# Four-stage network block: mixer, gated feed-forward, attention layer and scan layer

A Trainium2 kernel in Tile, and a series of changes to it. Each change is traced through the code, then its result is given.

The kernel sends 256 tokens of width 2048 through four stages, `mixer`, `ffn`, `even` and `odd`, with matrix products built from high and low float32r parts. `ws` and `ts` stream weight tiles through TensorE into `acc` banks and call `self.tick()` after each pair of row tiles, so a product over 16 row tiles makes 8 ticks. `spread` queues a list of small work items at `len(items) / ticks` items per tick, which places vector, scalar, DMA and small matmul work between the products, and `flush` issues whatever remains of a list. In `odd`, `k_post` writes blocks to DRAM in `md`, `inverse` turns them into `xd32`, and the scan units of `slots()` read those through `load_inverses`. Dependencies and slot waits are derived from the order in which the code issues reads and writes, so the order of the queued items decides what each read sees.

## The inputs

The reference program's inputs, by name, type and shape:

~~~text
x: float32 [1, 256, 2048]
mix_pre_g: float32 [1, 2048]
mix_post_g: float32 [1, 2048]
w_in: float32 [1, 2048, 9216]
rpb: float32 [1, 8, 15, 31]
w_attn_o: float32 [1, 1024, 2048]
w_dw: float32 [1, 31, 1024]
b_dw: float32 [1, 1024]
conv_ln_g: float32 [1, 1024]
conv_ln_b: float32 [1, 1024]
w_conv_o: float32 [1, 1024, 2048]
w_out: float32 [1, 2048, 2048]
ffn_pre_g: float32 [1, 2048]
ffn_post_g: float32 [1, 2048]
w_gate_up: float32 [1, 2048, 11264]
w_down: float32 [1, 5632, 2048]
ev_w_in_2: float32 [1, 2048, 6144]
ev_w_pool_2: float32 [1, 4, 256, 256]
ev_pool_scale_2: float32 [1, 1024]
ev_w_out_2: float32 [1, 2048, 2048]
od_mu_2: float32 [1, 6, 2048]
od_w_r_2: float32 [1, 2048, 2048]
od_w_k_2: float32 [1, 2048, 2048]
od_w_v_2: float32 [1, 2048, 2048]
od_w_g_2: float32 [1, 2048, 2048]
od_w0_2: float32 [1, 2048]
od_w1_2: float32 [1, 2048, 96]
od_w2_2: float32 [1, 96, 2048]
od_a0_2: float32 [1, 2048]
od_a1_2: float32 [1, 2048, 96]
od_a2_2: float32 [1, 96, 2048]
od_k_k_2: float32 [1, 2048]
od_k_a_2: float32 [1, 2048]
od_r_k_2: float32 [1, 32, 64]
od_gn_w_2: float32 [1, 2048]
od_gn_b_2: float32 [1, 2048]
od_w_o_2: float32 [1, 2048, 2048]
ln_g_2: float32 [2, 2048]
ln_b_2: float32 [2, 2048]
~~~

## The kernel

This version passes the check below. Parts that the changes do not touch are left out, as marked.

~~~python
import math
from collections import deque
from contextlib import ExitStack
import concourse.bass as bass
import concourse.tile as tile
from concourse import mybir
F32 = mybir.dt.float32
F32R = mybir.dt.float32r
AF = mybir.ActivationFunctionType
ALU = mybir.AluOpType
AX = mybir.AxisListType
P = 128
T = 256
D = 2048
KT = D // P
DFF = 5632
FT = DFF // P
NH = 8
NEG = -1.0e30
ALPHA = 4.0 ** 0.25
DECAY = math.exp(-0.5)
VECS = [("mix_pre_g", "mix_pre_g", 16), ("ffn_pre_g", "ffn_pre_g", 16), ("b_dw", "b_dw", 8),
# ... lines 23 to 26 left out
VCOL = {}
for _name, _, _n in VECS:
    VCOL[_name] = sum(n for m, _, n in VECS if m in VCOL)
class Mega:
    def __init__(self, ctx, tc, a, out):
        self.ctx, self.tc, self.nc, self.a, self.out = ctx, tc, tc.nc, a, out
        self.bg, self.loads, self.ready = [], deque(), deque()
        self.cp = ctx.enter_context(tc.tile_pool(name="const", bufs=1))
        self.wp = ctx.enter_context(tc.tile_pool(name="wts", bufs=1))
        self.split_pool, self.depth = (self.wp, 4), 3
        self.xp = ctx.enter_context(tc.tile_pool(name="ring", bufs=16))
        self.sp = ctx.enter_context(tc.tile_pool(name="small", bufs=2))
        self.c1 = ExitStack()
        self.sp1 = self.c1.enter_context(tc.tile_pool(name="small1", bufs=1))
        self.pacc = ctx.enter_context(tc.tile_pool(name="pacc", bufs=4, space=bass.MemoryType.PSUM))
        self.paux = ctx.enter_context(tc.tile_pool(name="paux", bufs=4, space=bass.MemoryType.PSUM))
    def acc(self):
        return self.pacc.tile([P, 512], F32, tag="acc", name="acc")
    def aux(self):
        return self.paux.tile([P, 512], F32, tag="aux", name="aux")
    def xk(self):
        return self.xp.tile([P, 2, T], F32R, tag="xk", name="xk")
    def split(self, t, src, p=P):
        self.nc.scalar.activation(out=t[:p, 0], in_=src, func=AF.Copy)
        self.nc.vector.tensor_tensor(out=t[:p, 1], in0=src, in1=t[:p, 0].bitcast(F32), op=ALU.subtract)
    def tick(self):
        with self.tc.issue_after(self.paced.ins):
            for q in list(self.bg):
# ... lines 55 to 58 left out
                if not q[0]:
                    self.bg.remove(q)
    def spread(self, items, ticks):
        q = [deque(items), len(items) / max(1, ticks), 0.999]
        self.bg.append(q)
        return q
    def ahead(self, make, first, wait, n=KT, fetch=None):
        X = [make(k) for k in range(first)]
        items = [lambda: None] * (2 * wait) + self.fetching(lambda k: X.append(make(k)), first, n, fetch)
        self.spread(items, len(items) / 2)
        return X
    def fetching(self, make, first, n, fetch):
        def go(k):
            def run():
                for i in range(k if k == first else k + 2, min(k + 3, n)):
                    if fetch:
                        fetch(i)
                if k >= first:
                    make(k)
            return run
        return [go(k) for k in range(first, n)]
    def flush(self, q):
        while q[0]:
            q[0].popleft()()
        if q in self.bg:
            self.bg.remove(q)
    def plan(self, *products):
        for name, col0, k0, k1, by_head in products:
            W = self.a[name][0]
            if name == "ev_w_pool_2":
                src = W.rearrange("g (k p) d -> p (g k) d", p=P)[:, k0:k1]
                self.loads.append(((name, col0, k0), [(slice(0, P), src)], 4, 256))
                continue
            for k in range(k0, k1, 2):
                src = W[k * P:k * P + 2 * P, col0:col0 + 512]
                parts = [(slice(0, P), src.rearrange("(k p) n -> p k n", p=P))] if not by_head else [
                    (slice(64 * b, 64 * b + 64), src[b * P:b * P + P].rearrange("(h r) n -> r h n", h=2))
                    for b in range(2)]
                self.loads.append(((name, col0, k), parts, 2, 512))
    def next_w(self, *key):
        while self.loads and len(self.ready) < self.depth:
            k, *args = self.loads.popleft()
            self.ready.append((k, self.split_w(*args)))
        k, w = self.ready.popleft()
        assert k == key, (k, key)
        return w
    def split_w(self, parts, kch, n):
        nc = self.nc
        wp, bufs = self.split_pool
        raw = self.wp.tile([P, kch, n], F32, tag="wraw", name="wraw", bufs=4)
        for rows, src in parts:
            nc.sync.dma_start(out=raw[rows], in_=src)
        wh = wp.tile([P, kch, n], F32R, tag="wh", name="wh", bufs=bufs)
        wl = wp.tile([P, kch, n], F32R, tag="wl", name="wl", bufs=bufs)
# ... lines 113 to 115 left out
    def ws(self, W, col0, X, evac):
        nc = self.nc
        kt = self.a[W].shape[1] // P
        ps = [self.acc() for _ in range(4)]
        for k0 in range(0, kt, 2):
            wh, wl = self.next_w(W, col0, k0)
            for n in range(4):
                c = slice(n * P, n * P + P)
                o = ps[n][:, :T]
                for kk in range(2):
                    k = k0 + kk
                    x = X[k]
                    nc.tensor.matmul(o, wh[:, kk, c], x[:, 0], start=k == 0, stop=False)
                    nc.tensor.matmul(o, wh[:, kk, c], x[:, 1], start=False, stop=False)
                    nc.tensor.matmul(o, wl[:, kk, c], x[:, 0], start=False, stop=k == kt - 1)
                if k0 + 2 == kt:
                    evac(n, o)
            self.tick()
    def ts(self, W, col0, X, evac, tiles=None):
        nc = self.nc
        k1, k2 = tiles or (0, self.a[W].shape[1] // P)
        ps = [self.acc() for _ in range(2)]
        for k0 in range(k1, k2, 2):
            wh, wl = self.next_w(W, col0, k0)
            for t in range(2):
                c = slice(t * P, t * P + P)
                for kk in range(2):
                    k = k0 + kk
                    x = X[k - k1]
                    nc.tensor.matmul(ps[t], x[:, 0, c], wh[:, kk], start=k == k1, stop=False)
                    nc.tensor.matmul(ps[t], x[:, 0, c], wl[:, kk], start=False, stop=False)
                    nc.tensor.matmul(ps[t], x[:, 1, c], wh[:, kk], start=False, stop=k == k2 - 1)
                if k0 + 2 == k2:
                    evac(t, ps[t])
            self.tick()
    def rpow(self, src, n, scale, eps):
        nc = self.nc
        r = self.sp.tile([P, 8], F32, tag="rpow", name="rpow", bufs=4)
# ... lines 154 to 156 left out
    def tok_bcast(self, r, tag, pool=None):
        nc = self.nc
        ps = self.aux()
        for t in range(2):
            dg = self.sp1.tile([P, P], F32, tag="diag", name="diag", bufs=2)
            nc.vector.tensor_scalar(out=dg, in0=self.ident, scalar1=r[:, t:t + 1], scalar2=None, op0=ALU.mult)
            nc.tensor.matmul(ps[:, t * P:t * P + P], self.ones, dg, start=True, stop=True)
        b = (pool or self.sp1).tile([P, T], F32, tag=tag, name=tag, bufs=1)
        nc.scalar.activation(out=b, in_=ps[:, :T], func=AF.Copy)
        return b
    def ssq_parts(self):
        return self.sp.tile([P, 2, 4], F32, tag="ssq", name="ssq", bufs=4)
    def square_sum(self, src, dst):
        junk = self.sp1.tile([P, 512], F32, tag="junk", name="junk", bufs=1)
        self.nc.scalar.activation(out=junk, in_=src, func=AF.Square, accum_out=dst)
    def ssq_total(self, parts):
        s = self.sp.tile([P, 2], F32, tag="ssqt", name="ssqt")
        self.nc.vector.tensor_reduce(out=s, in_=parts, axis=AX.X, op=ALU.add)
        return s
# ... lines 176 to 180 left out
    def row_bc(self, vec, c0, n=512):
        t = self.sp.tile([P, 512], F32, tag="rowbc", name="rowbc", bufs=2)
        self.nc.scalar.dma_start(out=t[:, :n], in_=vec[:, c0:c0 + n].broadcast_to((P, n)))
        return t
    def constants(self):
        nc, cp, a = self.nc, self.cp, self.a
        self.ident = cp.tile([P, P], F32, name="ident")
# ... lines 188 to 190 left out
        self.ones = cp.tile([P, P], F32, name="ones")
        nc.gpsimd.memset(self.ones, 1.0)
        self.mhalf = cp.tile([P, 16], F32, name="mhalf")
# ... lines 194 to 196 left out
        self.vec = cp.tile([P, nblk * P], F32, name="vec")
        st = self.sp1.tile([P, nblk, P], F32, name="vst")
# ... lines 199 to 204 left out
    def v1(self, name, i):
        c = VCOL[name] + i
        return self.vec[:, c:c + 1]
    def load_x(self):
        self.h = self.cp.tile([P, 2, D], F32, name="h")
# ... lines 210 to 229 left out
            def evac(t, ps):
                self.square_sum(ps, parts[:, t, c:c + 1])
                o = alloc(t, c)
                nc.vector.tensor_tensor(out=o, in0=ps, in1=g, op=ALU.mult)
                fg[(t, c)] = o
            return evac
        return start
    def residual_rms(self, parts, fg, gain):
# ... lines 238 to 240 left out
        X = []
# ... lines 242 to 253 left out
    def mixer(self):
        nc, a = self.nc, self.a
        ctx = ExitStack()
        pp = ctx.enter_context(self.tc.tile_pool(name="mix", bufs=1))
        W = "w_in"
        def slab(shape, dt=F32):
            return pp.tile(shape, dt, tag="slab", name="slab", bufs=6)
        parts = self.ssq_parts()
        X = []
# ... lines 263 to 269 left out
        zp = pp.tile([P, 8, T + 30], F32, name="zp")
# ... lines 271 to 273 left out
        def ev_ca(n, ps):
            t = pp.tile([P, T], F32, tag="ca", name="ca", bufs=4)
            nc.vector.tensor_tensor(out=t, in0=ps, in1=rbc, op=ALU.mult)
            ca[n] = t
        def ev_cb(i):
            def evac(n, ps):
                t = pp.tile([P, T], F32, tag="cb", name="cb", bufs=2)
                nc.vector.tensor_tensor(out=t, in0=ps, in1=rbc, op=ALU.mult)
                nc.scalar.activation(out=t, in_=t, func=AF.Sigmoid)
                nc.vector.tensor_tensor(out=zp[:, 4 * i + n, 15:15 + T], in0=ca[n], in1=t, op=ALU.mult)
# ... lines 284 to 289 left out
            def go():
                src = zp[:, n, j:j + T]
                if j == 0:
                    nc.vector.tensor_scalar(out=zc[:, n], in0=src, scalar1=self.v1("w_dw", n),
                                            scalar2=self.v1("b_dw", n), op0=ALU.mult, op1=ALU.add)
                else:
                    nc.vector.scalar_tensor_tensor(out=zc[:, n], in0=src, scalar=self.v1("w_dw", j * 8 + n),
                                                   in1=zc[:, n], op0=ALU.mult, op1=ALU.add)
            return go
        taps = self.spread([tap(n, j) for n in range(8) for j in range(31)], 48 + 32 + 16 + 12)
        q, k, v = slab([P, NH, T]), slab([P, NH, T]), slab([P, 2, 1024])
        def ev_to(dst, i):
            def evac(n, ps):
                nc.vector.tensor_tensor(out=dst[:, 4 * i + n], in0=ps, in1=rbc, op=ALU.mult)
            return evac
# ... lines 305 to 309 left out
            def ev_v(t, ps, c=c):
                nc.vector.tensor_scalar(out=v[:, t, c * 512:c * 512 + 512], in0=ps, scalar1=r[:, t:t + 1],
                                        scalar2=None, op0=ALU.mult)
            self.ts(W, 2048 + 512 * c, X, ev_v)
        dp = ctx.enter_context(self.tc.tile_pool(name="rep", bufs=1, space=bass.MemoryType.DRAM))
        rep = dp.tile([NH * 15, 64 * 31], F32, name="rep")
        rt = pp.tile([NH * 15, 31], F32, name="rt")
# ... lines 317 to 322 left out
        def head(h):
            st = {}
            def s0():
                t2 = pp.tile([P, 6, 64], F32, tag="t2", name="t2", bufs=3)
# ... lines 327 to 337 left out
            def s1():
# ... lines 339 to 342 left out
                s = pp.tile([P, 2, T], F32, tag="s", name="s", bufs=2)
# ... lines 344 to 348 left out
                m = pp.tile([P, 2], F32, tag="m", name="m", bufs=2)
                nc.vector.tensor_reduce(out=m, in_=s, axis=AX.X, op=ALU.max)
                nc.vector.tensor_scalar(out=m, in0=m, scalar1=-1.0, scalar2=None, op0=ALU.mult)
                sm = pp.tile([P, 2], F32, tag="sm", name="sm", bufs=2)
# ... lines 353 to 360 left out
            def s2():
# ... lines 362 to 367 left out
                pt = pp.tile([P, 2, T], F32, tag="pt", name="pt", bufs=2)
# ... lines 369 to 374 left out
        ga = pp.tile([P, KT, T], F32, name="ga")
# ... lines 376 to 382 left out
        def conv_mean():
# ... lines 384 to 386 left out
            mn = pp.tile([P, T], F32, name="cmean")
# ... lines 388 to 390 left out
        def conv_var():
            pv = self.aux()
            sqs = []
            for n in range(8):
                sq = pp.tile([P, T], F32, tag="ca", name="sq", bufs=4)
                nc.scalar.activation(out=sq, in_=zc[:, n], func=AF.Square)
                nc.tensor.matmul(pv[:, :T], self.ones, sq, start=n == 0, stop=n == 7)
            row = pp.tile([1, T], F32, name="cvrow")
# ... lines 399 to 402 left out
            vs = pp.tile([P, 2], F32, name="cvar")
# ... lines 404 to 406 left out
        def conv_out(n):
            def go():
                t = pp.tile([P, T], F32, tag="cb", name="cz", bufs=2)
                nc.vector.tensor_tensor(out=zc[:, n], in0=zc[:, n], in1=cst["r"], op=ALU.mult)
                nc.vector.tensor_scalar(out=zc[:, n], in0=zc[:, n], scalar1=self.v1("conv_ln_g", n),
                                        scalar2=self.v1("conv_ln_b", n), op0=ALU.mult, op1=ALU.add)
                nc.scalar.activation(out=t, in_=zc[:, n], func=AF.Sigmoid)
                nc.vector.tensor_tensor(out=t, in0=t, in1=zc[:, n], op=ALU.mult)
                self.split(Xc[n], t)
# ... lines 416 to 418 left out
            def ev_a(n, ps, i=i):
                nc.vector.tensor_tensor(out=ga[:, 4 * i + n], in0=ps, in1=ga[:, 4 * i + n], op=ALU.mult)
# ... lines 421 to 434 left out
        M = []
# ... lines 436 to 446 left out
        fgs = pp.tile([P, 2, D], F32, tag="ga", name="fgs")
# ... lines 448 to 453 left out
    def ffn(self, X, parts):
        nc, a = self.nc, self.a
        ctx = ExitStack()
        pp = ctx.enter_context(self.tc.tile_pool(name="ffn", bufs=1))
        W = "w_gate_up"
        r = self.rpow(self.ssq_total(parts), 2, 1.0 / D, 1e-6)
        rbc = self.tok_bcast(r, "rbc")
        F = []
        for i in range(DFF // 512):
            gt = {}
            def ev_g(n, ps, gt=gt):
                t = pp.tile([P, T], F32, tag="gate", name="gate", bufs=5)
# ... lines 466 to 469 left out
            def ev_u(n, ps, gt=gt):
                t = gt[n]
                nc.vector.tensor_tensor(out=t, in0=ps, in1=t, op=ALU.mult)
                f = pp.tile([P, 2, T], F32R, tag="f", name="f", bufs=FT)
# ... lines 474 to 478 left out
        start = self.post_norm_evac(a["ffn_post_g"], parts, fg,
                                    lambda t, c: self.xp.tile([P, 512], F32, tag="xk", name="fg"))
        for c in range(4):
            self.ts("w_down", 512 * c, F, start(c))
        X, _ = self.residual_rms(parts, fg, None)
# ... lines 484 to 487 left out
        def evac(t, ps):
            s = slice(c * 512, c * 512 + 512)
            nc.vector.scalar_tensor_tensor(out=self.h[:, t, s], in0=self.h[:, t, s], scalar=ALPHA, in1=ps,
                                           op0=ALU.mult, op1=ALU.add)
            nc.vector.bn_stats(out=stats[:, t, c], in_=self.h[:, t, s])
        return evac
    def deepnorm_stats(self, stats):
        nc = self.nc
        mv = self.sp.tile([P, 2, 2], F32, tag="mv", name="mv")
        for t in range(2):
            nc.vector.bn_aggr(out=mv[:, t], in_=stats[:, t])
        vs = self.sp.tile([P, 2], F32, tag="mvv", name="mvv")
        nc.vector.tensor_copy(vs, mv[:, :, 1])
        r = self.rpow(vs, 2, 1.0, 1e-5)
        return mv, r
    def even(self, X):
        nc, a = self.nc, self.a
        ctx = ExitStack()
        pp = ctx.enter_context(self.tc.tile_pool(name="even", bufs=1))
        W = "ev_w_in_2"
        scale = 128.0 ** -0.5
        tri = pp.tile([P, P], F32, name="tri")
        nc.gpsimd.affine_select(out=tri, in_=self.ones, pattern=[[-1, P]], channel_multiplier=1, base=0,
                                compare_op=ALU.is_ge, fill=0.0)
        icnt = pp.tile([P, 4, T], F32, name="icnt")
        nc.scalar.dma_start(out=icnt.rearrange("p a b -> p (a b)"), in_=a["inv_count"].broadcast_to((P, 4 * T)))
        last = {}
        q = pp.tile([P, NH, T], F32, name="q")
        k = pp.tile([P, NH, T], F32, name="k")
        v = pp.tile([P, 2, 1024], F32, name="v")
        up = pp.tile([P, 8, 16 + T], F32, name="up")
        nc.gpsimd.memset(up[:, :, 0:16], 0.0)
        def ev_to(dst, i):
            def evac(n, ps):
                nc.scalar.activation(out=dst[:, 4 * i + n], in_=ps, func=AF.Copy)
# ... lines 523 to 528 left out
            def ev_v(t, ps, c=c):
                last["v"] = nc.scalar.activation(out=v[:, t, c * 512:c * 512 + 512], in_=ps, func=AF.Copy)
            self.ts(W, 2048 + 512 * c, X, ev_v)
        oa = pp.tile([P, NH, T], F32, name="oa")
        ob = pp.tile([P, NH, T], F32, name="ob")
        def head(h):
            st = {}
            def s1():
# ... lines 537 to 539 left out
                z = pp.tile([P, 384], F32, tag="z", name="z", bufs=3)
                nc.scalar.activation(out=z, in_=ps[:, :384], func=AF.Copy, scale=scale)
                e = pp.tile([P, 384], F32, tag="e", name="e", bufs=3)
# ... lines 543 to 572 left out
        def pool_group(g):
            st = {}
            def sums():
                cur = up[:, 2 * g:2 * g + 2]
                for lv in range(g + 1):
                    sh = 1 << lv
                    nxt = pp.tile([P, 2, 16 + T], F32, tag="win", name="win", bufs=4)
# ... lines 580 to 584 left out
            def means():
                for n in range(2):
                    d = pp.tile([P, T], F32, tag="pd", name="pd", bufs=2)
                    nc.vector.tensor_tensor(out=d, in0=st["sum"][:, n, 16:], in1=icnt[:, g], op=ALU.mult)
                    nc.vector.tensor_tensor(out=d, in0=d, in1=up[:, 2 * g + n, 16:], op=ALU.subtract)
                    x = pp.tile([P, 2, T], F32R, tag="evm", name="xpool", bufs=8)
# ... lines 591 to 599 left out
            def ev_u(n, ps, i=i):
                nc.scalar.activation(out=up[:, 4 * i + n, 16:16 + T], in_=ps, func=AF.Copy)
            self.ws(W, 4096 + 512 * i, X, ev_u)
            self.spread(sum((pool_group(2 * i + g) for g in range(2)), ()), 7 + 7 * i)
        M = [None] * KT
        gsb = pp.tile([P, NH, T], F32, name="gsb")
# ... lines 606 to 627 left out
        for i in range(2):
            def ev_ga(n, ps, i=i):
                t = pp.tile([P, T], F32, tag="gt", name="gt", bufs=2)
                nc.scalar.activation(out=t, in_=ps, func=AF.Silu)
                nc.vector.tensor_tensor(out=t, in0=t, in1=oa[:, 4 * i + n], op=ALU.mult)
                x = pp.tile([P, 2, T], F32R, tag="evm", name="evm", bufs=8)
# ... lines 634 to 640 left out
        stats = self.sp.tile([P, 2, 4, 6], F32, tag="stats", name="stats", bufs=1)
# ... lines 642 to 645 left out
    def layer_norm_h(self, mv, r, c):
        s = slice(c * 512, c * 512 + 512)
        for t in range(2):
            self.nc.vector.tensor_scalar(out=self.h[:, t, s], in0=self.h[:, t, s], scalar1=mv[:, t, 0:1],
                                         scalar2=r[:, t:t + 1], op0=ALU.subtract, op1=ALU.mult)
    def affine_h(self, layer, c, engines):
        nc = self.nc
        g = self.row_bc(self.a["ln_g_2"][layer:layer + 1], c * 512)
        b = self.row_bc(self.a["ln_b_2"][layer:layer + 1], c * 512)
        s = slice(c * 512, c * 512 + 512)
        for t in range(2):
            e = engines[t]
            e.tensor_tensor(out=self.h[:, t, s], in0=self.h[:, t, s], in1=g, op=ALU.mult)
            e.tensor_tensor(out=self.h[:, t, s], in0=self.h[:, t, s], in1=b, op=ALU.add)
    def odd(self, stats):
        nc, a = self.nc, self.a
        ctx = ExitStack()
        pp = ctx.enter_context(self.tc.tile_pool(name="odd", bufs=1))
        dp = ctx.enter_context(self.tc.tile_pool(name="spill", bufs=1, space=bass.MemoryType.DRAM))
        NG, CH = 4, 64
        HALF = (slice(0, 64), slice(64, 128))
        dma = nc.scalar.dma_start
        def g8(shape, name):
            return pp.tile(shape, F32, tag="g8", name=name, bufs=4)
        xf = pp.tile([P, KT, T + 1], F32, tag="xg", name="xf")
        nc.gpsimd.memset(xf[:, :, 0:1], 0.0)
        if stats is not None:
            mv, r = self.deepnorm_stats(stats)
        xd = dp.tile([P, KT, T + 1], F32, name="xd")
        hd = dp.tile([P, 4, 2, 512], F32, name="hd")
        def mix_tile(i, k, x, src=None, dx=None):
            d = pp.tile([P, T], F32, tag="mixd", name="mixd", bufs=2)
            src = xf[:, k] if src is None else src
            if dx is None:
                dx = d
                nc.gpsimd.tensor_tensor(out=d, in0=src[:, 0:T], in1=src[:, 1:], op=ALU.subtract)
            nc.vector.scalar_tensor_tensor(out=d, in0=dx, scalar=self.v1("mu", i * KT + k), in1=src[:, 1:],
                                           op0=ALU.mult, op1=ALU.add)
            self.split(x, d)
            return x
        def mix(i):
            return self.ahead(lambda k: mix_tile(i, k, self.xk()), 0, 3)
        def first_tile(k):
            if stats is not None and k % 4 == 0:
                self.layer_norm_h(mv, r, k // 4)
            ps = self.transpose_fm(self.h, k)
            if stats is None:
                nc.scalar.activation(out=xf[:, k, 1:], in_=ps, func=AF.Copy)
            else:
                nc.scalar.activation(out=xf[:, k, 1:], in_=ps, func=AF.Identity, scale=self.v1("ln_g", k),
                                     bias=self.v1("ln_b", k))
            nc.gpsimd.tensor_tensor(out=dx[:, k], in0=xf[:, k, 0:T], in1=xf[:, k, 1:], op=ALU.subtract)
            return mix_tile(0, k, self.xk(), dx=dx[:, k])
        def const(name, shape):
            return pp.tile(shape, F32, name=name)
        def sel(t, pattern, mult, base, op):
            nc.gpsimd.affine_select(out=t, in_=t, pattern=pattern, channel_multiplier=mult, base=base,
                                    compare_op=op, fill=0.0)
        lctx = ExitStack()
        lp = lctx.enter_context(self.tc.tile_pool(name="lora", bufs=1))
        dx = lp.tile([P, KT, T], F32, name="dx")
        X = self.ahead(first_tile, 6, 0)
# ... lines 708 to 711 left out
        reset = lp.tile([P, 4, CH + 1], F32, name="reset")
# ... lines 713 to 723 left out
        rd = [dp.tile([P, 1024], F32, name=f"rd{j}") for j in range(NG)]
        def ev_w(n, ps):
            sg = lp.tile([P, 4, CH + 1], F32, tag="sg", name="sg", bufs=2)
# ... lines 727 to 733 left out
        def ev_a(n, ps):
            nc.scalar.activation(out=aa[n // 8][:, n % 8], in_=ps, func=AF.Sigmoid, bias=self.v1("a0", n))
        def lora(i, w1, w2, func, evac):
# ... lines 737 to 739 left out
            def view(t, i):
                return t.rearrange("p (k n) -> p k n", n=96) if i < 2 else t[:96, :pieces[i].shape[1]]
            def fetch(i):
                def go():
                    st["raw"] = raw = lp.tile([P, 768], F32, tag="lw", name="lw", bufs=1)
                    nc.sync.dma_start(out=view(raw, i), in_=pieces[i])
                return go
            def divide(i):
                def go():
                    wh = lp.tile([P, 768], F32R, tag="lh", name="lh", bufs=2)
                    wl = lp.tile([P, 768], F32R, tag="ll", name="ll", bufs=2)
                    raw, wh, wl = (view(t, i) for t in (st["raw"], wh, wl))
                    nc.scalar.activation(out=wh, in_=raw, func=AF.Copy)
                    nc.vector.tensor_tensor(out=wl, in0=raw, in1=wh.bitcast(F32), op=ALU.subtract)
                    st["w", i] = wh, wl
                return go
            def prep(k):
                def go():
                    st[k] = mix_tile(i, k, lp.tile([P, 2, T], F32R, tag="lm", name="lm", bufs=3), dx=dx[:, k])
                return go
            def first(k):
                def go():
                    if k == 0:
                        st["ps"] = self.aux()[:96, :T]
                    (wh, wl), x, ps = st["w", k // 8], st[k], st["ps"]
                    nc.tensor.matmul(ps, wh[:, k % 8], x[:, 0], start=k == 0, stop=False)
                    nc.tensor.matmul(ps, wh[:, k % 8], x[:, 1], start=False, stop=False)
                    nc.tensor.matmul(ps, wl[:, k % 8], x[:, 0], start=False, stop=k == KT - 1)
                return go
            def middle():
                lt = lp.tile([P, T], F32, tag="lt", name="lt", bufs=1)
                nc.scalar.activation(out=lt[:96], in_=st["ps"], func=func)
                st["x"] = lp.tile([P, 2, T], F32R, tag="lx", name="lx", bufs=1)
                self.split(st["x"], lt[:96], 96)
            def second(n):
                def go():
                    (wh, wl), x = st["w", 2 + n // 6], st["x"]
                    c = slice(n % 6 * P, n % 6 * P + P)
                    o = self.aux()[:, :T]
                    nc.tensor.matmul(o, wh[:, c], x[:96, 0], start=True, stop=False)
                    nc.tensor.matmul(o, wh[:, c], x[:96, 1], start=False, stop=False)
                    nc.tensor.matmul(o, wl[:, c], x[:96, 0], start=False, stop=True)
                    evac(n, o)
                return go
            out = [divide(0), fetch(1), prep(0), prep(1)]
            for k in range(KT):
                out += [first(k)] + ([prep(k + 2)] if k + 2 < KT else [])
                out += {4: [divide(1), fetch(2)], 12: [divide(2), fetch(3)]}.get(k, [])
            out += [middle]
            for n in range(KT):
                out += [second(n)] + {1: [divide(3), fetch(4)], 7: [divide(4)]}.get(n, [])
            return fetch(0), out
        get_w, lora_w = lora(1, a["od_w1_2"][0], a["od_w2_2"][0], AF.Tanh, ev_w)
        get_a, lora_a = lora(4, a["od_a1_2"][0], a["od_a2_2"][0], AF.Copy, ev_a)
        get_w()
        q = self.spread(lora_w[:-6] + [get_a] + lora_w[-6:] + lora_a, 30)
        for j in range(NG):
            def ev_r(n, ps, j=j):
                rr = lp.tile([P, T], F32, tag="rr", name="rr", bufs=3)
                nc.scalar.activation(out=rr, in_=ps, func=AF.Copy)
                nc.sync.dma_start(out=rd[j][:, n * T:n * T + T], in_=rr)
            if j == 1:
                self.spread([lambda c=c: nc.sync.dma_start(out=xd[:, 2 * c:2 * c + 2], in_=xf[:, 2 * c:2 * c + 2])
                             for c in range(8)], 16)
                if stats is not None:
                    self.spread([lambda c=c: self.affine_h(0, c, (nc.gpsimd, nc.gpsimd)) for c in range(4)], 14)
            if j == 3:
                self.spread([lambda c=c: nc.sync.dma_start(out=hd[:, c], in_=self.h[:, :, c * 512:c * 512 + 512])
                             for c in range(4)], 12)
                Xk = mix(2)
            self.ws("od_w_r_2", 512 * j, X, ev_r)
        self.flush(q)
        lctx.close()
        spill = [dp.tile([P, 2, 2, 2, 4, 2, CH], F32, name=f"spill{j}") for j in range(NG)]
        vd = dp.tile([T, D], F32, name="vd")
        md = [dp.tile([2, 2, 2, 16, 32, 32], F32, name=f"md{s}") for s in range(2)]
        xd32 = [dp.tile([2, 2, 2, 16, 32, 32], F32, name=f"xi{s}") for s in range(2)]
        kctx = ExitStack()
        kp = kctx.enter_context(self.tc.tile_pool(name="proj", bufs=1))
        def w4(name):
            return kp.tile([P, 4, 4, CH + 1], F32, tag="w4", name=name, bufs=9)
        def t4(name):
            return w4(name).rearrange("p a b c -> p (a b c)")[:, :1024]
        v64 = lambda t: t.rearrange("p (n s) -> p n s", s=CH)
        v44 = lambda t: t.rearrange("p (n c s) -> p n c s", n=4, c=4)
        def store(j, role, t, src):
            for cp in range(2):
                nc.sync.dma_start(out=spill[j][:, cp, role, t], in_=v44(src)[:, :, 2 * cp:2 * cp + 2, :])
        def k_post(j, kr, kk):
            st = {}
            csg = cs[j // 2][:, 4 * (j % 2):4 * (j % 2) + 4]
            ag = aa[j // 2][:, 4 * (j % 2):4 * (j % 2) + 4].rearrange("p n t -> p (n t)")
            def norm():
                st["rn"] = sq = t4("sq")
                nc.scalar.activation(out=sq, in_=kk, func=AF.Square)
                ps = self.aux()
                for t in range(2):
# ... lines 837 to 840 left out
                rs = self.sp.tile([P, 16], F32, tag="rs", name="rs", bufs=2)
# ... lines 842 to 883 left out
            def row_k2():
                nc.vector.tensor_tensor(out=kr, in0=kr, in1=st["ei"], op=ALU.mult)
                store(j, 1, 1, kr)
            def blocks(cp):
                def go():
                    ps = self.aux().rearrange("p (u s) -> p u s", u=8)
                    for h2, hs in enumerate(HALF):
                        for u in range(8):
                            i = u % 4 * 4 + 2 * cp + u // 4
                            nc.tensor.matmul(ps[hs, u], v64(kk)[hs, i], v64(st["at"])[hs, i], start=True, stop=True)
                    mt = kp.tile([P, 8, CH], F32, tag="mt", name="mt", bufs=2)
                    nc.vector.tensor_tensor(out=mt, in0=ps, in1=gmask[:, 0, 0:CH].unsqueeze(1).broadcast_to((P, 8, CH)),
                                            op=ALU.mult)
                    for h2 in range(2):
                        for b in range(2):
                            nc.sync.dma_start(
                                out=md[j // 2][j % 2, h2, b, cp * 8:cp * 8 + 8].rearrange("u s t -> s u t"),
                                in_=mt[h2 * 64 + b * 32:h2 * 64 + b * 32 + 32, :, b * 32:b * 32 + 32])
# ... lines 902 to 905 left out
        for j in range(NG):
            kr, kk = t4("kr"), t4("kk")
            def ev_k(n, ps, i, kr=kr, kk=kk):
                c = slice(n * T, n * T + T)
                nc.scalar.activation(out=kr[:, c], in_=ps, func=AF.Copy)
                nc.scalar.activation(out=kk[:, c], in_=ps, func=AF.Copy, scale=self.v1("k_k", i + n))
            if j == 3:
                Xv = mix(3)
            self.ws("od_w_k_2", 512 * j, Xk, lambda n, ps, j=j: ev_k(n, ps, 4 * j))
            if q:
                self.flush(q)
            q = self.spread(k_post(j, kr, kk), 7 if j < 3 else 15)
        vall = self.h
        def inverse(s):
            st = {}
            def load():
                st["t"] = t = pp.tile([P, 3, 32, 32], F32, tag="xg", name="inv32")
                nc.sync.dma_start(out=t[:, 0], in_=md[s].rearrange("g h b u s t -> (g h b u) s t"))
                nc.gpsimd.memset(t[:, 1], 0.0)
                diag = t[:, 1].rearrange("p s t -> p (s t)")[:, 0:1024:33]
                nc.gpsimd.memset(diag, 1.0)
            def column(i):
                def go():
                    m, x, w = (st["t"][:, n] for n in range(3))
                    n = 31 - i
                    w = w.rearrange("p s t -> p (s t)")[:, :n * (i + 1)].rearrange("p (s j) -> p s j", s=n)
                    nc.vector.tensor_tensor(out=w, in0=m[:, i, i + 1:].unsqueeze(2).broadcast_to((P, n, i + 1)),
                                            in1=x[:, i:i + 1, 0:i + 1].broadcast_to((P, n, i + 1)), op=ALU.mult)
                    nc.vector.tensor_tensor(out=x[:, i + 1:, 0:i + 1], in0=x[:, i + 1:, 0:i + 1], in1=w, op=ALU.add)
                return go
            def store():
                nc.sync.dma_start(out=xd32[s].rearrange("g h b u s t -> (g h b u) s t"), in_=st["t"][:, 1])
            return [load] + [column(i) for i in range(31)] + [store]
        def product_v(j):
            def ev_v(t, ps):
                c = slice(j * 512, j * 512 + 512)
                nc.scalar.activation(out=vall[:, t, c], in_=ps, func=AF.Copy)
                nc.sync.dma_start(out=vd[t * P:t * P + P, c], in_=vall[:, t, c])
            self.ts("od_w_v_2", 512 * j, Xv, ev_v)
        product_v(0)
        iq = self.spread(inverse(0), 13)
        product_v(1)
        self.flush(q)
        kctx.close()
        sctx = ExitStack()
        rp = sctx.enter_context(self.tc.tile_pool(name="scan", bufs=1))
        gnw = rp.tile([P, KT, CH], F32, name="gnw")
        gnb = rp.tile([P, KT, CH], F32, name="gnb")
        for h2 in range(2):
            for t, n in ((gnw, "gn_w"), (gnb, "gn_b")):
                r0 = VCOL[n]
                nc.sync.dma_start(out=t[HALF[1 - h2]], in_=a["vecs"][r0:r0 + KT, HALF[h2]].unsqueeze(0)
                                  .broadcast_to((64, KT, CH)))
        xn = [rp.tile([P, KT, CH], F32, name=f"xn{i}") for i in range(2)]
        for t in xn:
            nc.gpsimd.memset(t, 0.0)
        ov = self.h.rearrange("p t (n s) -> p (t n) s", s=CH)
        def r4(tag, name, shape=(4, CH), bufs=4):
            return rp.tile([P, *shape], F32, tag=tag, name=name, bufs=bufs)
        def bank(n=CH):
            return self.aux()[:, :4 * n].rearrange("p (u s) -> p u s", s=n)
        def bc4(x):
            return x.unsqueeze(2).broadcast_to((P, 4, CH))
        PAIRS = [(h2, HALF[h2], HALF[1 - h2], p) for h2 in range(2) for p in range(4)]
        state = [None] * NG
        def load_inverses(j):
            for h2 in range(2):
                for b in range(2):
                    o = h2 * 64 + b * 32
                    nc.sync.dma_start(out=xn[j % 2][o:o + 32, :, b * 32:b * 32 + 32],
                                      in_=xd32[j // 2][j % 2, h2, b].rearrange("u s t -> s u t"))
        def unit(j, c):
            st = {}
            col = (slice(0, 64), slice(64, 128))
            def load():
                w = g8([P, 2048], "unit")
                st["ar"] = w[:, 0:512].rearrange("p (n s) -> p n s", n=4)
                st["bk"] = w[:, 512:1024].rearrange("p (n s) -> p n s", n=4)
                st["G"] = w[:, 1024:].rearrange("p (h n s) -> p h n s", h=2, n=4)
                d = w[:, 0:1024].rearrange("p (tn s) -> p tn s", s=P)
                for h2, hs in enumerate(HALF):
                    for role in range(2):
                        nc.sync.dma_start(
                            out=d[hs, :, col[h2 ^ role]],
                            in_=spill[j][hs, c // 2, role].rearrange("p t n c s -> p (t n) c s")[:, :, c % 2])
                st["Z"] = r4("Z", "Z", (2, 4, CH))
                for h2 in range(2):
                    nc.sync.dma_start(
                        out=st["Z"][HALF[1 - h2], h2],
                        in_=vd[c * CH:c * CH + CH, j * 512:j * 512 + 512].rearrange(
                            "t (n h s) -> t h n s", n=4, h=2)[:, h2])
# ... lines 997 to 1008 left out
            def pre():
                G, Z = st["G"], st["Z"]
                X = xn[j % 2][:, 4 * c:4 * c + 4]
# ... lines 1012 to 1026 left out
            def join():
# ... lines 1028 to 1038 left out
                b = self.sp.tile([P, 4], F32, tag="bonus", name="bonus", bufs=3)
# ... lines 1040 to 1044 left out
            def seq_s():
                S = state[j]
# ... lines 1047 to 1052 left out
            def seq_u():
                Z = st["Z"]
# ... lines 1055 to 1065 left out
            def seq_o():
                S, Z = state[j], st["Z"]
# ... lines 1068 to 1084 left out
            def norm():
                O = st["O"]
                m = self.sp.tile([P, 4], F32, tag="gm", name="gm", bufs=3)
                nc.vector.tensor_reduce(out=m, in_=O, axis=AX.X, op=ALU.add)
                nc.gpsimd.tensor_scalar(out=m, in0=m, scalar1=1.0 / CH, scalar2=None, op0=ALU.mult)
                nc.vector.tensor_tensor(out=O, in0=O, in1=bc4(m), op=ALU.subtract)
                st["sq"] = r4("sq", "sq", bufs=2)
                nc.scalar.activation(out=st["sq"], in_=O, func=AF.Square)
            def norm2():
                O = st["O"]
                v = self.sp.tile([P, 4], F32, tag="gv", name="gv", bufs=3)
                nc.vector.tensor_reduce(out=v, in_=st["sq"], axis=AX.X, op=ALU.add)
                r = self.rpow(v, 4, 1.0 / CH, 64e-5)
                nc.vector.tensor_tensor(out=O, in0=O, in1=gnw[:, 4 * j:4 * j + 4], op=ALU.mult)
                nc.vector.tensor_tensor(out=O, in0=O, in1=bc4(r[:, :4]), op=ALU.mult)
                nc.gpsimd.tensor_tensor(out=O, in0=O, in1=st["vb"], op=ALU.add)
            return load, gram, pre, join, seq_s, seq_u, seq_o, norm, norm2
        def slots():
            S = [[] for _ in range(80)]
            for j in range(NG):
                for c in range(4):
                    t = 7 + 6 * (4 * (j // 2) + c) + j % 2
                    u = unit(j, c)
                    for f, d in zip(u, (-7, -5, -3, -1, 0, 2, 4, 6, 7)):
                        S[t + d].append((c, j, f))
                    if c == 0:
                        S[t - 7].insert(0, (0, j, lambda j=j: load_inverses(j)))
            def run(fs):
                def go():
                    for _, _, f in fs:
                        f()
                return go
            while not S[-1]:
                S.pop()
            return [run(fs) for fs in S]
        gd = dp.tile([KT, P, T], F32, name="gd")
        gk = {}
        def fetch_gate(k):
            gk[k] = pp.tile([P, T + 1], F32, tag="xl", name="gk", bufs=4)[:, :T]
            nc.sync.dma_start(out=gk[k], in_=gd[k])
        def output(k):
            ps, os = self.aux()[:, :T], HALF[1 - k % 2]
            for c in range(4):
                n = 16 * (k // 4) + 4 * c + k % 4 // 2 * 2
                nc.tensor.transpose(ps[:, c * CH:c * CH + CH], ov[os, n:n + 2].rearrange("p n s -> p (n s)"),
                                    self.ident[os, os])
            d = pp.tile([P, T], F32, tag="mixd", name="od", bufs=2)
            nc.vector.tensor_tensor(out=d, in0=ps, in1=gk[k], op=ALU.mult)
            x = self.xk()
            self.split(x, d)
            return x
        for j in range(2, NG):
            if j == 3:
                self.flush(iq)
                iq = self.spread(inverse(1), 20)
                Xo2 = []
                sq = self.spread(slots() + self.fetching(lambda k: Xo2.append(output(k)), 8, KT, fetch_gate),
                                 8 + 32 + 15)
                xl = {}
                def fetch(k):
                    xl[k] = pp.tile([P, T + 1], F32, tag="xl", name="xl", bufs=4)
                    nc.sync.dma_start(out=xl[k], in_=xd[:, k])
                Xg = self.ahead(lambda k: mix_tile(5, k, self.xk(), xl[k]), 0, 3, fetch=fetch)
            product_v(j)
        for i in range(NG):
            def ev_g(n, ps, i=i):
                gt = rp.tile([P, T], F32, tag="gt", name="gt", bufs=2)
                nc.scalar.activation(out=gt, in_=ps, func=AF.Silu)
                k = 4 * i + n - n % 2
                nc.sync.dma_start(out=gd[k:k + 2, n % 2 * CH:n % 2 * CH + CH], in_=gt)
            if i == 3:
                Xo = self.ahead(output, 0, 3, 8, fetch_gate)
            self.ws("od_w_g_2", 512 * i, Xg, ev_g)
        hr = pp.tile([P, 2, D], F32, tag="xg", name="hr")
        self.spread([lambda c=c: nc.sync.dma_start(out=hr[:, :, c * 512:c * 512 + 512], in_=hd[:, c])
                     for c in range(4)], 6)
        for c in range(4):
            def ev_o(t, ps, c=c):
                q = hr[:, t, c * 512:c * 512 + 512]
                nc.vector.scalar_tensor_tensor(out=q, in0=q, scalar=ALPHA, in1=ps, op0=ALU.mult, op1=ALU.add)
            self.ts("od_w_o_2", 512 * c, Xo, ev_o, (0, 8))
        self.flush(sq)
        sctx.close()
        op = ctx.enter_context(self.tc.tile_pool(name="out", bufs=1))
        lg, lb = self.h[:, 0], self.h[:, 1]
        def norm_vector(dst, src, c):
            s = slice(c * 512, c * 512 + 512)
            return lambda: nc.sync.dma_start(out=dst[:, s], in_=src[1:2, s].broadcast_to((P, 512)))
        self.spread([norm_vector(t, a[n], c) for t, n in ((lg, "ln_g_2"), (lb, "ln_b_2")) for c in range(4)], 10)
        stats = self.sp.tile([P, 2, 4, 6], F32, tag="stats", name="stats", bufs=1)
        def ev_f(c):
            def evac(t, ps):
                q = hr[:, t, c * 512:c * 512 + 512]
                nc.vector.tensor_tensor(out=q, in0=q, in1=ps, op=ALU.add)
                nc.vector.bn_stats(out=stats[:, t, c], in_=q)
            return evac
# ... lines 1181 to 1185 left out
        for t in range(2):
            ps = self.acc()
            tok = slice(t * P, t * P + P)
            with ExitStack() as order:
                if t:
# ... lines 1191 to 1197 left out
            mv = self.sp.tile([P, 2], F32, tag="mvo", name="mvo")
            nc.vector.bn_aggr(out=mv, in_=stats[:, t])
            r = self.rpow(mv[:, 1:2], 1, 1.0, 1e-5)[:, 0:1]
            nm = self.sp.tile([P, 1], F32, tag="nm", name="nm")
# ... lines 1202 to 1215 left out
    def finish(self, src):
        for t in range(2):
            self.nc.sync.dma_start(out=self.out[0, t * P:t * P + P], in_=src[:, t])
    def schedule(self, stages):
        def cols(name, *col0, k0=0, k1=None, by_head=False):
            k1 = k1 or self.a[name].shape[1] // P
            self.plan(*[(name, c, k0, k1, by_head) for c in col0])
        def all_cols(name, n=2048, first=0, **kw):
            cols(name, *range(first, first + n, 512), **kw)
        if "mix" in stages:
# ... lines 1226 to 1248 left out
    def run(self, stages):
        self.schedule(stages)
        self.load_x()
        self.constants()
        X = None
        if "mix" in stages:
            X, parts = self.mixer()
        if "ffn" in stages:
            if X is None:
                parts = self.ssq_parts()
                for t in range(2):
                    for c in range(4):
                        self.square_sum(self.h[:, t, c * 512:c * 512 + 512], parts[:, t, c:c + 1])
                X = [self.to_fm(k, "ffn_pre_g") for k in range(KT)]
            X = self.ffn(X, parts)
        self.c1.close()
        if "even" in stages:
            if X is None:
                X = [self.to_fm(k) for k in range(KT)]
            self.even(X)
            if "odd" not in stages:
                mv, r = self.deepnorm_stats(self.even_stats)
                for c in range(4):
                    self.layer_norm_h(mv, r, c)
                    self.affine_h(0, c, (self.nc.vector, self.nc.vector))
        if "odd" in stages:
            self.odd(self.even_stats if "even" in stages else None)
        else:
            self.finish(self.h)
_INS = [
# ... lines 1279 to 1295 left out
def build(nc, arrays, stages=("mix", "ffn", "even", "odd")):
    a = {}
    for n, x in arrays.items():
        a[n] = nc.dram_tensor(f"in_{n}", x.shape, mybir.dt.from_np(x.dtype), kind="ExternalInput").ap()
    out = nc.dram_tensor("out_0", (1, T, D), F32, kind="ExternalOutput").ap()
# ... lines 1301 to 1311 left out
~~~

## The check

Each version is built for the chip and then run in the instruction-level simulator with its race detector on. The run must end, and the outputs must be finite and agree with the reference within bounds. A version can fail by a data race (a PSUM bank conflict among them), a semaphore race, a deadlock, NaN or inf, wrong values, a read of memory that it has not written, or a refusal by the build. The simulator fills memory that was never written with NaN and refuses most reads of bytes that still belong to an earlier tile. Tile gives a tile its slot at its first write; tiles of one tag take their slots in the order in which the code first writes them, while other ready work may be reordered; a deadlock over slots is found when the kernel is built.

## Change 1, to the kernel above

~~~diff
--- before.py
+++ after.py
@@ -70,7 +70,7 @@
     def fetching(self, make, first, n, fetch):
         def go(k):
             def run():
-                for i in range(k if k == first else k + 2, min(k + 3, n)):
+                for i in range(k if k == first else k + 3, min(k + 4, n)):
                     if fetch:
                         fetch(i)
                 if k >= first:
@@ -799,13 +799,11 @@
                 nc.scalar.activation(out=rr, in_=ps, func=AF.Copy)
                 nc.sync.dma_start(out=rd[j][:, n * T:n * T + T], in_=rr)
             if j == 1:
-                self.spread([lambda c=c: nc.sync.dma_start(out=xd[:, 2 * c:2 * c + 2], in_=xf[:, 2 * c:2 * c + 2])
-                             for c in range(8)], 16)
+                nc.sync.dma_start(out=xd, in_=xf)
                 if stats is not None:
                     self.spread([lambda c=c: self.affine_h(0, c, (nc.gpsimd, nc.gpsimd)) for c in range(4)], 14)
             if j == 3:
-                self.spread([lambda c=c: nc.sync.dma_start(out=hd[:, c], in_=self.h[:, :, c * 512:c * 512 + 512])
-                             for c in range(4)], 12)
+                dma(out=hd, in_=self.h)
                 Xk = mix(2)
             self.ws("od_w_r_2", 512 * j, X, ev_r)
         self.flush(q)
@@ -943,7 +941,7 @@
                 nc.sync.dma_start(out=vd[t * P:t * P + P, c], in_=vall[:, t, c])
             self.ts("od_w_v_2", 512 * j, Xv, ev_v)
         product_v(0)
-        iq = self.spread(inverse(0), 13)
+        iq = self.spread(inverse(0), 18)
         product_v(1)
         self.flush(q)
         kctx.close()
@@ -1156,8 +1154,7 @@
                 Xo = self.ahead(output, 0, 3, 8, fetch_gate)
             self.ws("od_w_g_2", 512 * i, Xg, ev_g)
         hr = pp.tile([P, 2, D], F32, tag="xg", name="hr")
-        self.spread([lambda c=c: nc.sync.dma_start(out=hr[:, :, c * 512:c * 512 + 512], in_=hd[:, c])
-                     for c in range(4)], 6)
+        nc.sync.dma_start(out=hr, in_=hd)
         for c in range(4):
             def ev_o(t, ps, c=c):
                 q = hr[:, t, c * 512:c * 512 + 512]
@@ -1167,10 +1164,8 @@
         sctx.close()
         op = ctx.enter_context(self.tc.tile_pool(name="out", bufs=1))
         lg, lb = self.h[:, 0], self.h[:, 1]
-        def norm_vector(dst, src, c):
-            s = slice(c * 512, c * 512 + 512)
-            return lambda: nc.sync.dma_start(out=dst[:, s], in_=src[1:2, s].broadcast_to((P, 512)))
-        self.spread([norm_vector(t, a[n], c) for t, n in ((lg, "ln_g_2"), (lb, "ln_b_2")) for c in range(4)], 10)
+        nc.sync.dma_start(out=lg, in_=a["ln_g_2"][1:2].broadcast_to((P, D)))
+        nc.sync.dma_start(out=lb, in_=a["ln_b_2"][1:2].broadcast_to((P, D)))
         stats = self.sp.tile([P, 2, 4, 6], F32, tag="stats", name="stats", bufs=1)
         def ev_f(c):
             def evac(t, ps):
~~~

The change deepens the `fetching` lookahead by one, replaces the piecewise copies of `xd`, `hd`, `hr`, `lg` and `lb` with whole transfers, and spreads `inverse(0)` over 18 ticks. Two things are to be checked: whether the four `xl` slots suffice for every tile fetched ahead and not yet consumed, and whether `self.h` returns in `hr` with each element in place through the differently shaped `hd`.

At `first` a list fetches four tiles; each later `go(k)` fetches only `k + 3`, then calls `make(k)`. Tiles `k` to `k + 3` are then live, and the slot taken is that of `k - 1`, read one item earlier. Tag "xl" has `bufs=4`. From `j == 3`, `Xg` ends in tick 11 and `Xo` runs in ticks 33 to 39. The gate fetches in `sq` are items 59 to 66, at 66/55 per tick, from tick 49. Their uses of `xl` never overlap.

`self.h`, `hd` and `hr` each hold 4096 contiguous floats per partition. The store of `gt`, `[128, 256]`, into a `[2, 64, 256]` slice of `gd` already copies in order between unlike shapes. Element `(t, d)` goes to position `2048 t + d` and returns from it. The `affine_h` list ends within 14 of the 16 ticks before `j == 3`, so `hd` takes finished values, and `first_tile` completes `xf` in the first 5 ticks, before the copy to `xd` at `j == 1`.

`inverse(0)` has 33 items for 18 ticks, and 16 ticks precede `j == 3`; `self.flush(iq)` issues the remainder before `slots()` is spread. `lg` and `lb` are loaded after `self.flush(sq)`, hence after the last `output`.

Verdict: it passes the check.

Result: the version passed the check.

## Change 2, to the kernel above

~~~diff
--- before.py
+++ after.py
@@ -951,11 +951,10 @@
         rp = sctx.enter_context(self.tc.tile_pool(name="scan", bufs=1))
         gnw = rp.tile([P, KT, CH], F32, name="gnw")
         gnb = rp.tile([P, KT, CH], F32, name="gnb")
-        for h2 in range(2):
-            for t, n in ((gnw, "gn_w"), (gnb, "gn_b")):
-                r0 = VCOL[n]
-                nc.sync.dma_start(out=t[HALF[1 - h2]], in_=a["vecs"][r0:r0 + KT, HALF[h2]].unsqueeze(0)
-                                  .broadcast_to((64, KT, CH)))
+        def load_gain(t, name, h2):
+            r0 = VCOL[name]
+            nc.sync.dma_start(out=t[HALF[1 - h2]], in_=a["vecs"][r0:r0 + KT, HALF[h2]].unsqueeze(0)
+                              .broadcast_to((64, KT, CH)))
         xn = [rp.tile([P, KT, CH], F32, name=f"xn{i}") for i in range(2)]
         for t in xn:
             nc.gpsimd.memset(t, 0.0)
@@ -1109,6 +1108,9 @@
                         S[t + d].append((c, j, f))
                     if c == 0:
                         S[t - 7].insert(0, (0, j, lambda j=j: load_inverses(j)))
+            for i, (t, n) in enumerate(((gnb, "gn_b"), (gnw, "gn_w"))):
+                for h2 in range(2):
+                    S[4 * i + 1 + 2 * h2].append((0, 0, lambda t=t, n=n, h2=h2: load_gain(t, n, h2)))
             def run(fs):
                 def go():
                     for _, _, f in fs:
@@ -1135,8 +1137,6 @@
             return x
         for j in range(2, NG):
             if j == 3:
-                self.flush(iq)
-                iq = self.spread(inverse(1), 20)
                 Xo2 = []
                 sq = self.spread(slots() + self.fetching(lambda k: Xo2.append(output(k)), 8, KT, fetch_gate),
                                  8 + 32 + 15)
~~~

The change moves the `gnw` and `gnb` loads into `slots()` through `load_gain`, and removes `self.flush(iq)` and the spread of `inverse(1)` at `j == 3`. Two things are to be checked: whether each half of `gnb` and `gnw` is loaded before its first reader in the scan, and whether `xd32[0]` and `xd32[1]` are both written before `load_inverses` reads them.

`load_gain` is appended to `S[4 * i + 1 + 2 * h2]`: the halves of `gnb` go to slots 1 and 3, those of `gnw` to slots 5 and 7. The first unit has `t = 7`, so its `join` runs in slot 6 and its `norm2`, which reads `gnw`, in slot 14. `gnb` is complete ahead of `join` and `gnw` ahead of `norm2`; the line that reads `gnb` is not among those printed.

`xd32[s]` has one writer, `store` inside `inverse(s)`. `inverse(0)` has 33 items over 13 ticks, and `product_v(1)` and `product_v(2)` give 16, so `xd32[0]` is stored before `slots()` is spread, even with the `flush` gone.

The removed line held the only call of `inverse(1)`. `md[1]` is still filled by `k_post(2)` and `k_post(3)`, but nothing loads it, and `xd32[1]` is never written. For `j = 2`, `c = 0`, `t` is 31, so slot 24 runs `load_inverses(2)`. Its first DMA reads the `[16, 32, 32]` slice `xd32[2 // 2][0, 0, 0]` into `xn[0]`. Every element of that slice is unwritten memory, which the simulator holds as NaN.

Verdict: it produces NaN or inf.

Result: the version produced NaN or inf.

~~~text
NonfiniteError: xi1_20345 has 16384 nan elements, 100%
~~~

## Change 3, on top of change 1

~~~diff
--- before.py
+++ after.py
@@ -672,7 +672,7 @@
         if stats is not None:
             mv, r = self.deepnorm_stats(stats)
         xd = dp.tile([P, KT, T + 1], F32, name="xd")
-        hd = dp.tile([P, 4, 2, 512], F32, name="hd")
+        hd = dp.tile([P, 2, D], F32, name="hd")
         def mix_tile(i, k, x, src=None, dx=None):
             d = pp.tile([P, T], F32, tag="mixd", name="mixd", bufs=2)
             src = xf[:, k] if src is None else src
@@ -1133,8 +1133,6 @@
             return x
         for j in range(2, NG):
             if j == 3:
-                self.flush(iq)
-                iq = self.spread(inverse(1), 20)
                 Xo2 = []
                 sq = self.spread(slots() + self.fetching(lambda k: Xo2.append(output(k)), 8, KT, fetch_gate),
                                  8 + 32 + 15)
~~~

The change gives `hd` the shape `[P, 2, D]` and removes `self.flush(iq)` and the spread of `inverse(1)` at `j == 3`. Two things are to be checked: whether `xd32[0]` and `xd32[1]` are both stored by `inverse` before `load_inverses` reads them, and whether the whole transfers from `self.h` to `hd` and from `hd` to `hr` agree on the new layout.

`inverse(s)` returns 33 items: `load`, 31 columns and `store`, and only `store` writes `xd32[s]`. The version it starts from spreads `inverse(0)` over 18 ticks, 1.83 items per tick from a credit of 0.999. `product_v(1)` and `product_v(2)` make 16 ticks, enough for 30 items. Tick 17 reaches 32, and `store` comes in tick 18. The removed `self.flush(iq)` was what issued the remainder at `j == 3`.

`slots()` inserts `load_inverses(0)` at the head of `S[0]`, since `t - 7` is 0. Its list has 66 items over 55 ticks, so slot 0 runs in the first tick of `product_v(3)`, tick 17. `load_inverses(0)` thus stands in code before the `store`, and the dependency holds the `store` behind the read. `xd32[0]` is read while still unwritten, as NaN.

A second fault is that `inverse(1)` is never called, so `xd32[1]` stays unwritten; `load_inverses(2)` sits in slot 24 and comes later. `hd`, `self.h` and `hr` are all `[P, 2, D]` and agree, so the layout plays no part in the NaN that is read for `xn[0]`.

Verdict: it produces NaN or inf.

Result: the version produced NaN or inf.

~~~text
NonfiniteError: xi0_20335 has 16384 nan elements, 100%
~~~
